# A change to a kernel

A Trainium2 kernel in Tile. Each change is traced through the code before it is run; then its result is given, and at the end why.

## The inputs

From the reference program:

~~~python
D_MODEL = 1024
BATCH = 1
SEQ = 1024
DEPTH = 1
MIX_WIDTH = D_MODEL
CONV_WIDTH = MIX_WIDTH // 2
CONV_GROUPS = 8
CONV_K = 3
RET_WIDTH = MIX_WIDTH - CONV_WIDTH
RET_HEADS = 4
RET_HEAD_DIM = RET_WIDTH // RET_HEADS
RET_CHUNK = 128
ROPE_BASE = 10000.0
D_FF = 4 * D_MODEL
NORM_EPS = 1e-6
IN_COLS = 3 * CONV_WIDTH + 4 * RET_WIDTH
kernel_name = "hymba_conv_retention_hybrid"
_drawn_inputs = setup_inputs
def setup_inputs(seed: int = 0) -> dict:
    key = jax.random.key(seed)
    ks = jax.random.split(key, 11)
    f32 = jnp.float32
    x = jax.random.normal(ks[0], (BATCH, SEQ, D_MODEL), f32)
    norm1_g = 1.0 + 0.05 * jax.random.normal(ks[1], (D_MODEL,), f32)
    w_in = jax.random.normal(ks[2], (D_MODEL, IN_COLS), f32) * D_MODEL ** -0.5
    conv_w = jax.random.normal(ks[3], (CONV_K, CONV_WIDTH), f32) * CONV_K ** -0.5
    conv_norm_g = 1.0 + 0.05 * jax.random.normal(ks[4], (CONV_WIDTH,), f32)
    ret_norm_g = 1.0 + 0.05 * jax.random.normal(ks[5], (RET_WIDTH,), f32)
    w_out = jax.random.normal(ks[6], (MIX_WIDTH, D_MODEL), f32) * MIX_WIDTH ** -0.5
    norm2_g = 1.0 + 0.05 * jax.random.normal(ks[7], (D_MODEL,), f32)
    w_up = jax.random.normal(ks[8], (D_MODEL, D_FF), f32) * D_MODEL ** -0.5
    w_down = jax.random.normal(ks[9], (D_FF, D_MODEL), f32) * D_FF ** -0.5
    final_norm_g = 1.0 + 0.05 * jax.random.normal(ks[10], (D_MODEL,), f32)
    return {"x": x, "norm1_g": norm1_g, "w_in": w_in, "conv_w": conv_w,
            "conv_norm_g": conv_norm_g, "ret_norm_g": ret_norm_g, "w_out": w_out,
            "norm2_g": norm2_g, "w_up": w_up, "w_down": w_down,
            "final_norm_g": final_norm_g}
def setup_inputs(seed=0):
    import zlib
    import numpy as np
    out = dict(_drawn_inputs(seed))
    spreads = {}
    factors = {'ret_norm_g': 3.195, 'conv_norm_g': 2.812}
    for name, (base, spread) in spreads.items():
        noise = np.random.default_rng([zlib.crc32(name.encode()), seed]).standard_normal(out[name].shape)
        drawn = base * np.exp(spread * noise) if base else spread * noise
        out[name] = __import__('jax').numpy.asarray(drawn.astype(out[name].dtype))
    for name, factor in factors.items():
        out[name] = (out[name] * factor).astype(out[name].dtype)
    return out
~~~

## The kernel

This version passes the check below.

~~~python
from contextlib import ExitStack
import numpy as np
import concourse.bass as bass
import concourse.tile as tile
from concourse import mybir
from concourse.masks import make_identity
from concourse._compat import with_exitstack
F32 = mybir.dt.float32
F32R = mybir.dt.float32r
AF = mybir.ActivationFunctionType
ALU = mybir.AluOpType
PSUM = bass.MemoryType.PSUM
P = 128
D = 1024
T = 1024
H = 512
KT = D // P
FF = 4096
NH = 4
NC_ = T // P
NBLK = FF // D
EPS = 1e-6
G1, G2, GF, CW, CG, RG = 0, 8, 16, 24, 36, 40
NSMALL = 44
IN_ORDER = [12, 13, 16, 17, 14, 15, 18, 19] + list(range(12)) + [20, 21, 22, 23]
@with_exitstack
def hybrid_layer(
    ctx: ExitStack,
    tc: tile.TileContext,
    xT: bass.AP,
    w_in: bass.AP,
    w_v: bass.AP,
    w_out: bass.AP,
    w_up: bass.AP,
    w_down: bass.AP,
    small: bass.AP,
    rope: bass.AP,
    decay: bass.AP,
    zeta: bass.AP,
    outT: bass.AP,
):
    nc = tc.nc
    act, dve, pool = nc.scalar, nc.vector, nc.gpsimd
    gammas = [1.0 - 2.0 ** (-5.0 - h) for h in range(NH)]
    cp = ctx.enter_context(tc.tile_pool(name="cp", bufs=1))
    big = ctx.enter_context(tc.tile_pool(name="big", bufs=40))
    wp = ctx.enter_context(tc.tile_pool(name="wp", bufs=2))
    tp = ctx.enter_context(tc.tile_pool(name="tp", bufs=5))
    pm = ctx.enter_context(tc.tile_pool(name="pm", bufs=4, space=PSUM))
    pr = ctx.enter_context(tc.tile_pool(name="pr", bufs=4, space=PSUM))
    mixer = ctx.enter_context(ExitStack())
    xp = mixer.enter_context(tc.tile_pool(name="xp", bufs=1))
    ctx.enter_context(tc.manual_schedule())
    n_ = [0]
    def nm(s):
        n_[0] += 1
        return f"{s}{n_[0]}"
    def unit(dt=F32, s="u"):
        return big.tile([P, T], dt, tag="u", name=nm(s))
    def tmp():
        return tp.tile([P, H], F32, tag="t", name=nm("t"))
    def whole(tag):
        return cp.tile([P, T], F32, tag=tag, name=nm(tag))
    def bank(pool_=None):
        return (pool_ or pm).tile([P, H], F32, tag="b", name=nm("b"))
    def f32(ap):
        return ap.bitcast(F32)
    hs = [slice(0, H), slice(H, T)]
    sm = cp.tile([P, NSMALL], F32, name="sm")
    nc.sync.dma_start(sm, small)
    xt = [unit(s="xt") for _ in range(KT)]
    wv = [unit(s="wv") for _ in range(KT // 2)]
    for k in range(KT):
        nc.sync.dma_start(xt[k][:, hs[0]], xT[k * P : (k + 1) * P, hs[0]])
        nc.sync.dma_start(wv[k // 2][:, hs[k % 2]], w_v[k * P : (k + 1) * P, :])
    for k in range(KT):
        nc.sync.dma_start(xt[k][:, hs[1]], xT[k * P : (k + 1) * P, hs[1]])
    stream = [w_in[f] for f in IN_ORDER] + [w_out[i] for i in range(KT)]
    for b in range(NBLK):
        stream += [w_up[b * KT + f] for f in range(KT)]
        stream += [w_down[b, i] for i in range(KT)]
    raws, parts = [], []
    def fetch_w():
        if stream:
            raw = wp.tile([P, KT, P], F32, tag="wr", name=nm("wr"))
            nc.sync.dma_start(raw, stream.pop(0))
            raws.append(raw)
    def split_w(raw, hi, lo):
        for c in (slice(0, 4), slice(4, 8)):
            act.copy(hi[:, c, :], raw[:, c, :])
            dve.tensor_sub(lo[:, c, :], raw[:, c, :], f32(hi[:, c, :]))
    def prepare_w():
        if raws:
            if len(stream) + len(raws) < KT - 1:
                hi = unit(F32R, "wdh").rearrange("p (a b) -> p a b", b=P)
                lo = unit(F32R, "wdl").rearrange("p (a b) -> p a b", b=P)
            else:
                hi = wp.tile([P, KT, P], F32R, tag="wh", name=nm("wh"))
                lo = wp.tile([P, KT, P], F32R, tag="wl", name=nm("wl"))
            split_w(raws.pop(0), hi, lo)
            parts.append((hi, lo))
            fetch_w()
    fetch_w()
    fetch_w()
    ones = cp.tile([P, P], F32, name="ones")
    dve.memset(ones, 1.0)
    onesr = cp.tile([P, P], F32R, name="onesr")
    dve.tensor_copy(onesr, ones)
    eps = cp.tile([P, 1], F32, name="eps")
    dve.memset(eps, EPS)
    blk = xp.tile([P, P], F32, name="blk")
    dve.memset(blk, 0.0)
    dve.memset(blk[0:64, 0:64], 1.0)
    dve.memset(blk[64:128, 64:128], 1.0)
    blkr = xp.tile([P, P], F32R, name="blkr")
    dve.tensor_copy(blkr, blk)
    ident = xp.tile([P, P], F32, name="ident")
    make_identity(nc, ident)
    def split_scaled(src, g, sl, hi, lo):
        act.activation(hi[:, sl], src[:, sl], AF.Copy, scale=g)
        dve.scalar_tensor_tensor(
            lo[:, sl], src[:, sl], g, f32(hi[:, sl]), ALU.mult, ALU.subtract
        )
    def add_square(ssq, src, sl, first):
        if first:
            act.square(ssq[:, sl], src[:, sl])
        else:
            t = tmp()
            n = sl.stop - sl.start
            act.square(t[:, :n], src[:, sl])
            pool.tensor_add(ssq[:, sl], ssq[:, sl], t[:, :n])
    uh = [unit(F32R, "uh") for _ in range(KT)]
    ul = [unit(F32R, "ul") for _ in range(KT)]
    vh = [unit(F32R, "vh") for _ in range(KT // 2)]
    vl = [unit(F32R, "vl") for _ in range(KT // 2)]
    ssq = whole("ssq")
    R = whole("R")
    for half, sl in enumerate(hs):
        for k in range(KT):
            split_scaled(xt[k], sm[:, G1 + k : G1 + k + 1], sl, uh[k], ul[k])
            if half == 0:
                vs = hs[k % 2]
                act.copy(vh[k // 2][:, vs], wv[k // 2][:, vs])
                dve.tensor_sub(vl[k // 2][:, vs], wv[k // 2][:, vs], f32(vh[k // 2][:, vs]))
            add_square(ssq, xt[k], sl, k == 0)
    prepare_w()
    dec = xp.tile([P, NH, P], F32, name="dec")
    nc.sync.dma_start(dec, decay)
    zxt = xp.tile([P, NH], F32, name="zxt")
    nc.sync.dma_start(zxt, zeta)
    ropes = [unit(s="rope") for _ in range(6)]
    for i, t in enumerate(ropes):
        nc.sync.dma_start(t, rope[i])
    def rnorm_tokens(ssq_, sl, R, pool_=pr):
        n = sl.stop - sl.start
        b = bank(pool_)
        nc.tensor.matmul(b[:, :n], ones, ssq_[:, sl], start=True, stop=True)
        t = tmp()
        act.activation(t[:, :n], b[:, :n], AF.Sqrt, bias=eps, scale=1.0 / D)
        dve.reciprocal(R[:, sl], t[:, :n])
    v = [unit(s="v") for _ in range(NC_ // 2)]
    rtok = cp.tile([P, NC_], F32, name="rtok")
    zr = xp.tile([P, NH, NC_], F32, name="zr")
    for half in range(2):
        vb = [bank(pr if half else pm) for _ in range(4)]
        for k in range(KT):
            vs = hs[k % 2]
            for a, b in ((uh, vh), (uh, vl), (ul, vh)):
                for i in range(4):
                    tsl = slice((half * 4 + i) * P, (half * 4 + i + 1) * P)
                    nc.tensor.matmul(
                        vb[i],
                        a[k][:, tsl],
                        b[k // 2][:, vs],
                        start=(k == 0 and a is uh and b is vh),
                        stop=(k == KT - 1 and a is ul),
                    )
            if half == 1 and k == 3:
                for sl in hs:
                    rnorm_tokens(ssq, sl, R, pm)
                for i in (0, 1, 4, 5, 2, 3):
                    pool.tensor_mul(ropes[i], ropes[i], R)
                for c, sl in ((0, hs[0]), (4, hs[1])):
                    t = tmp().rearrange("p (a b) -> p a b", b=P)
                    dve.tensor_mul(
                        t,
                        R[:, sl].rearrange("p (a b) -> p a b", b=P),
                        ident[:, None, :].to_broadcast([P, 4, P]),
                    )
                    dve.reduce_sum(rtok[:, c : c + 4], t, axis=mybir.AxisListType.X)
                for h in range(NH):
                    dve.tensor_scalar_mul(zr[:, h, :], rtok, zxt[:, h : h + 1])
        for i in range(4):
            c = half * 4 + i
            act.copy(v[c // 2][:, hs[c % 2]], vb[i])
    prepare_w()
    def project(w, rh, rl, segs=hs, korder=range(KT), mid={}):
        hi, lo = w
        out = [bank() for _ in segs]
        ks = list(korder)
        for n, k in enumerate(ks):
            if n in mid:
                mid[n]()
            for j, (a, r) in enumerate(((hi, rh), (hi, rl), (lo, rh))):
                for b, sl in zip(out, segs):
                    nc.tensor.matmul(
                        b[:, : sl.stop - sl.start],
                        a[:, k, :],
                        r[k][:, sl],
                        start=(n == 0 and j == 0),
                        stop=(n == len(ks) - 1 and j == 2),
                    )
        return out
    y_h = [None] * KT
    y_l = [None] * KT
    asked, begun, ending, y_ends = [], [], [], []
    def begin():
        while asked and 2 * len(begun) + len(ending) < 4:
            y, w, inv_n, done = asked.pop(0)
            sq = tmp()
            sh, slo = (xp.tile([P, H], F32R, tag="s", name=nm("s"), bufs=4) for _ in range(2))
            act.square(sq, y)
            act.copy(sh, sq)
            dve.tensor_sub(slo, sq, f32(sh))
            begun.append((w, sh, slo, inv_n, done))
    def sums():
        for w, sh, slo, inv_n, done in begun:
            b = bank(pr)
            nc.tensor.matmul(b, w, sh, start=True, stop=False)
            nc.tensor.matmul(b, w, slo, start=False, stop=True)
            rt = xp.tile([P, H], F32, tag="s", name=nm("r"), bufs=4)
            act.activation(rt, b, AF.Sqrt, bias=eps, scale=inv_n)
            ending.append((rt, done))
        begun.clear()
    def end():
        for rt, done in ending:
            dve.reciprocal(rt, rt)
        for rt, done in ending:
            done(rt)
        end_y()
        ending.clear()
    def put_y(idx, sl, yn):
        act.copy(y_h[idx][:, sl], yn)
        y_ends.append((y_l[idx][:, sl], yn, y_h[idx][:, sl]))
    def end_y():
        for lo, yn, hi in y_ends:
            dve.tensor_sub(lo, yn, f32(hi))
        y_ends.clear()
    def new_y(idx):
        if y_h[idx] is None:
            y_h[idx], y_l[idx] = unit(F32R, "yh"), unit(F32R, "yl")
    steps = []
    def step():
        while steps:
            try:
                next(steps[0])
                break
            except StopIteration:
                steps.pop(0)
    def tile_in(evac, more=False):
        z = project(parts.pop(0), uh, ul, mid={4: step, 7: sums} if more else {7: sums})
        prepare_w()
        evac(z)
        step()
        begin()
        end()
    def rot_tiles(ct, st):
        ac, as_ = unit(s="ac"), unit(s="as")
        def evac_a(A):
            for half, sl in enumerate(hs):
                dve.tensor_mul(ac[:, sl], A[half], ct[:, sl])
                dve.tensor_mul(as_[:, sl], A[half], st[:, sl])
        tile_in(evac_a, True)
        q = [unit(s="q") for _ in range(2)]
        def evac(B):
            for half, sl in enumerate(hs):
                t2, t3 = tmp(), tmp()
                dve.tensor_mul(t2, B[half], st[:, sl])
                dve.tensor_mul(t3, B[half], ct[:, sl])
                lo_, up_ = slice(0, 64), slice(64, 128)
                pool.tensor_sub(q[0][lo_, sl], ac[lo_, sl], t2[lo_])
                dve.tensor_sub(q[1][lo_, sl], ac[up_, sl], t2[up_])
                dve.tensor_add(q[0][up_, sl], t3[lo_], as_[lo_, sl])
                pool.tensor_add(q[1][up_, sl], t3[up_], as_[up_, sl])
        tile_in(evac, True)
        return q
    o_n = {}
    def gate_tile(h):
        g = unit(s="g")
        def evac(z):
            new_y(4 + h)
            t = [tmp(), tmp()]
            for half, sl in enumerate(hs):
                dve.tensor_mul(t[half], z[half], R[:, sl])
                act.activation(g[:, sl], t[half], AF.Silu)
            for half, sl in enumerate(hs):
                dve.scalar_tensor_tensor(
                    t[half], g[:, sl], sm[:, RG + h : RG + h + 1], o_n[h][:, sl],
                    ALU.mult, ALU.mult,
                )
                put_y(4 + h, sl, t[half])
            end_y()
        tile_in(evac)
    def retention(p, q, k):
        h0 = 2 * p
        S = None
        pend = None
        o = [unit(s="o") for _ in range(2)]
        for c in range(NC_ + 1):
            new = None
            if c < NC_:
                sl = slice(c * P, (c + 1) * P)
                bs = bank(pr)
                for j in range(2):
                    nc.tensor.matmul(
                        bs[:, j * P : (j + 1) * P], k[j][:, sl], q[j][:, sl], start=True, stop=True
                    )
                kz = None
                if c < NC_ - 1:
                    bt = bank(pr)
                    for j in range(2):
                        nc.tensor.transpose(bt[:, j * P : (j + 1) * P], k[j][:, sl], ident)
                sc = xp.tile([P, 2 * P], F32, tag="h", name=nm("h"), bufs=4)
                dve.scalar_tensor_tensor(
                    sc, bs[:, : 2 * P], rtok[:, c : c + 1],
                    dec[:, h0 : h0 + 2, :].rearrange("p a b -> p (a b)"), ALU.mult, ALU.mult,
                )
                if c < NC_ - 1:
                    kz = xp.tile([P, 2 * P], F32, tag="h", name=nm("h"), bufs=4)
                    for j in range(2):
                        act.activation(
                            kz[:, j * P : (j + 1) * P],
                            bt[:, j * P : (j + 1) * P],
                            AF.Copy,
                            scale=zr[:, h0 + j, c : c + 1],
                        )
                new = (c, sc, kz)
            if pend is not None:
                pc, sc, kz = pend
                psl = slice(pc * P, (pc + 1) * P)
                vt = v[pc // 2]
                v0 = (pc % 2) * H + h0 * P
                bo = bank(pr)
                for j in range(2):
                    js = slice(j * P, (j + 1) * P)
                    vj = vt[:, v0 + j * P : v0 + (j + 1) * P]
                    nc.tensor.matmul(bo[:, js], vj, sc[:, js], start=True, stop=(S is None))
                    if S is not None:
                        nc.tensor.matmul(bo[:, js], S[:, js], q[j][:, psl], start=False, stop=True)
                if kz is not None:
                    bk = bank(pr)
                    for j in range(2):
                        js = slice(j * P, (j + 1) * P)
                        vj = vt[:, v0 + j * P : v0 + (j + 1) * P]
                        nc.tensor.matmul(bk[:, js], kz[:, js], vj, start=True, stop=True)
                for j in range(2):
                    act.copy(o[j][:, psl], bo[:, j * P : (j + 1) * P])
                if kz is not None:
                    Sn = xp.tile([P, 2 * P], F32, tag="S", name=nm("S"), bufs=2)
                    if S is None:
                        dve.tensor_copy(Sn, bk[:, : 2 * P])
                    else:
                        for j in range(2):
                            js = slice(j * P, (j + 1) * P)
                            dve.scalar_tensor_tensor(
                                Sn[:, js], S[:, js], gammas[h0 + j] ** P, bk[:, js], ALU.mult, ALU.add
                            )
                    S = Sn
                if pc % 4 == 3:
                    half = pc // 4
                    for j in range(2):
                        def done(rt, j=j, half=half):
                            pool.tensor_mul(o[j][:, hs[half]], o[j][:, hs[half]], rt)
                            o_n[h0 + j] = o[j]
                        asked.append((o[j][:, hs[half]], onesr, 1.0 / P, done))
            pend = new
            yield
    def conv_tiles(i):
        a, cv = unit(s="a"), unit(s="cv")
        w = [sm[:, CW + 3 * i + j : CW + 3 * i + j + 1] for j in range(3)]
        def evac_c(z):
            for half, sl in enumerate(hs):
                dve.tensor_mul(a[:, sl], z[half], R[:, sl])
        def evac_h(z):
            for half, sl in enumerate(hs):
                t = tmp()
                dve.tensor_mul(t, z[half], R[:, sl])
                pool.tensor_mul(a[:, sl], a[:, sl], t)
            for sl in hs:
                act.activation(cv[:, sl], a[:, sl], AF.Copy, scale=w[2])
                for j in (1, 2):
                    to = slice(max(sl.start, j), sl.stop)
                    dve.scalar_tensor_tensor(
                        cv[:, to], a[:, to.start - j : to.stop - j], w[2 - j], cv[:, to],
                        ALU.mult, ALU.add,
                    )
        def evac_b(z):
            new_y(i)
            for half, sl in enumerate(hs):
                t = tmp()
                dve.tensor_mul(t, z[half], R[:, sl])
                pool.tensor_mul(a[:, sl], t, cv[:, sl])
                def done(rt, sl=sl):
                    yn = tmp()
                    dve.scalar_tensor_tensor(
                        yn, a[:, sl], sm[:, CG + i : CG + i + 1], rt, ALU.mult, ALU.mult
                    )
                    put_y(i, sl, yn)
                asked.append((a[:, sl], blkr, 1.0 / 64, done))
        for evac in (evac_c, evac_h, evac_b):
            tile_in(evac)
    q0 = rot_tiles(ropes[0], ropes[1])
    k0 = rot_tiles(ropes[4], ropes[5])
    steps.append(retention(0, q0, k0))
    q1 = rot_tiles(ropes[2], ropes[3])
    k1 = rot_tiles(ropes[4], ropes[5])
    steps.append(retention(1, q1, k1))
    for i in range(4):
        conv_tiles(i)
    for h in range(NH):
        gate_tile(h)
    assert not (steps and next(steps[0], 1) is None) and not asked and not begun
    x2 = [unit(s="x2") for _ in range(KT)]
    for i in range(KT):
        nc.sync.dma_start(x2[i], xT[i * P : (i + 1) * P, :])
    u2h = [unit(F32R, "u2h") for _ in range(KT)]
    u2l = [unit(F32R, "u2l") for _ in range(KT)]
    ssq2 = whole("ssq")
    for i in range(KT):
        z = project(parts.pop(0), y_h, y_l)
        for half, sl in enumerate(hs):
            dve.tensor_add(x2[i][:, sl], x2[i][:, sl], z[half])
            split_scaled(x2[i], sm[:, G2 + i : G2 + i + 1], sl, u2h[i], u2l[i])
            add_square(ssq2, x2[i], sl, i == 0)
        prepare_w()
    R2 = whole("R")
    mixer.close()
    def second_norm():
        for sl in hs:
            rnorm_tokens(ssq2, sl, R2)
    for b in range(NBLK):
        hh, hl = [], []
        for f in range(KT):
            z = project(parts.pop(0), u2h, u2l, mid={6: second_norm} if b == 0 and f == 0 else {})
            prepare_w()
            th, tl = unit(F32R, "hh"), unit(F32R, "hl")
            for half, sl in enumerate(hs):
                a = tmp()
                act.activation(a, z[half], AF.Relu)
                pool.tensor_mul(a, a, R2[:, sl])
                s = tmp()
                act.square(s, a)
                dve.tensor_copy(th[:, sl], s)
                dve.tensor_sub(tl[:, sl], s, f32(th[:, sl]))
            hh.append(th)
            hl.append(tl)
        if b < NBLK - 1:
            for i in range(KT):
                z = project(parts.pop(0), hh, hl)
                for half, sl in enumerate(hs):
                    dve.tensor_add(x2[i][:, sl], x2[i][:, sl], z[half])
                prepare_w()
    wd = []
    R3, ssq3 = whole("R"), whole("ssq")
    def finish(sl):
        rnorm_tokens(ssq3, sl, R3)
        for i in range(KT):
            dve.scalar_tensor_tensor(
                x2[i][:, sl], x2[i][:, sl], sm[:, GF + i : GF + i + 1], R3[:, sl],
                ALU.mult, ALU.mult,
            )
            nc.sync.dma_start(outT[i * P : (i + 1) * P, sl], x2[i][:, sl])
    last = None
    for sl in (slice(0, 512), slice(512, 768), slice(768, 1024)):
        n = sl.stop - sl.start
        for i in range(KT):
            if len(wd) == i:
                wd.append(parts.pop(0))
            z = project(wd[i], hh, hl, segs=[sl])[0]
            dve.tensor_add(x2[i][:, sl], x2[i][:, sl], z[:, :n])
            add_square(ssq3, x2[i], sl, i == 0)
            prepare_w()
            if i == 1 and last:
                finish(last)
        last = sl
    finish(last)
def _constants():
    half = P // 2
    inv = np.float32(1) / (10000.0 ** (np.arange(half) / half)).astype(np.float32)
    ang = (np.arange(T, dtype=np.float32)[None, :] * inv[:, None]).astype(np.float64)
    cos, sin = (np.tile(f(ang), (2, 1)) for f in (np.cos, np.sin))
    lg = np.log(1.0 - 2.0 ** (-5.0 - np.arange(NH)))
    i = np.arange(P)
    xi = np.exp(lg[:, None] * (np.arange(T) % P + 1.0)[None])
    xi = [np.repeat(xi[2 * p : 2 * p + 2], half, axis=0) for p in range(2)]
    rope = np.stack([cos * xi[0], sin * xi[0], cos * xi[1], sin * xi[1], cos, sin])
    scale = P**-0.5
    decay = np.where(
        (i[None, :] >= i[:, None])[:, None, :],
        np.exp(lg[None, :] * (-1.0 - i)[:, None])[:, :, None] * scale,
        0.0,
    )
    zeta = np.exp(lg[None, :] * (P - 1.0 - i)[:, None]) * scale
    return [np.ascontiguousarray(a, np.float32) for a in (rope, decay, zeta)]
def kernel(x, norm1_g, w_in, conv_w, conv_norm_g, ret_norm_g, w_out, norm2_g, w_up, w_down,
           final_norm_g):
    import concourse.bacc as bacc
    from concourse.bass_utils import run_bass_kernel_spmd
    def arr(a):
        return np.asarray(a)
    def cols(a, n):
        return arr(a).reshape(n, P).T
    def tiles(w, order):
        w = arr(w)
        return np.stack([w[:, o].reshape(-1, P, P).transpose(1, 0, 2) for o in order])
    wi = arr(w_in)
    r = np.arange(P)
    order = []
    for i in range(4):
        order += [H + i * P + r, 2 * H + i * P + r, i * P + r]
    half = np.arange(64)
    for base in (3 * H, 4 * H):
        for p in range(2):
            for part in range(2):
                order.append(
                    np.concatenate([base + (2 * p + j) * P + part * 64 + half for j in range(2)])
                )
    for i in range(4):
        order.append(6 * H + i * P + r)
    full = [i * P + r for i in range(KT)]
    wd = arr(w_down)
    small = np.concatenate(
        [
            cols(norm1_g, 8),
            cols(norm2_g, 8),
            cols(final_norm_g, 8),
            arr(conv_w).reshape(3, 4, P).transpose(2, 1, 0).reshape(P, 12),
            cols(conv_norm_g, 4),
            cols(ret_norm_g, 4),
        ],
        axis=1,
    )
    rope, decay, zeta = _constants()
    arrays = {
        "xT": arr(x)[0].T,
        "w_in_t": tiles(wi, order),
        "w_v": wi[:, 5 * H : 6 * H],
        "w_out_t": tiles(w_out, full),
        "w_up_t": tiles(w_up, [i * P + r for i in range(FF // P)]),
        "w_down_t": np.stack([tiles(wd[b * D : (b + 1) * D], full) for b in range(FF // D)]),
        "small": small,
        "rope": rope,
        "decay": decay,
        "zeta": zeta,
    }
    arrays = {k: np.ascontiguousarray(a) for k, a in arrays.items()}
    nc = bacc.Bacc(
        "TRN2", target_bir_lowering=False, num_devices=1, dynamic_dma_scratch_size=1024
    )
    args = [
        nc.dram_tensor(k, a.shape, mybir.dt.from_np(a.dtype), kind="ExternalInput").ap()
        for k, a in arrays.items()
    ]
    args.append(nc.dram_tensor("outT", (D, T), F32, kind="ExternalOutput").ap())
    with tile.TileContext(nc) as tc:
        hybrid_layer(tc, *args)
    res = run_bass_kernel_spmd(nc, [arrays], core_ids=[0])
    return np.ascontiguousarray(res.results[0]["outT"].T)[None]
~~~

## The check

Each version is built for the chip and then run in the instruction-level simulator with its race detector on. The run must end, and the outputs must be finite and agree with the reference within bounds. A version can fail by a data race, a semaphore race, a deadlock, NaN or inf, wrong values, a read of memory that it has not written, or a refusal by the build. The simulator fills memory that was never written with NaN and refuses most reads of bytes that still belong to an earlier tile. Tile gives a tile its slot at its first write; tiles of one tag take their slots in the order in which the code first writes them, while other ready work may be reordered; a deadlock over slots is found when the kernel is built.

## Change 1, to the kernel above

~~~diff
--- before.py
+++ after.py
@@ -18,8 +18,11 @@
 FF = 4096
 NH = 4
 NC_ = T // P
-NBLK = FF // D
+HB = 512
+NBLK = FF // HB
+NP_ = FF // (2 * P)
 EPS = 1e-6
+BLOCKS = ("11", "12", "21", "22")
 G1, G2, GF, CW, CG, RG = 0, 8, 16, 24, 36, 40
 NSMALL = 44
 IN_ORDER = [12, 13, 16, 17, 14, 15, 18, 19] + list(range(12)) + [20, 21, 22, 23]
@@ -44,8 +47,9 @@
     gammas = [1.0 - 2.0 ** (-5.0 - h) for h in range(NH)]
     cp = ctx.enter_context(tc.tile_pool(name="cp", bufs=1))
     big = ctx.enter_context(tc.tile_pool(name="big", bufs=40))
-    wp = ctx.enter_context(tc.tile_pool(name="wp", bufs=2))
-    tp = ctx.enter_context(tc.tile_pool(name="tp", bufs=5))
+    rw = ctx.enter_context(tc.tile_pool(name="rw", bufs=4))
+    wp = ctx.enter_context(tc.tile_pool(name="wp", bufs=4))
+    tp = ctx.enter_context(tc.tile_pool(name="tp", bufs=6))
     pm = ctx.enter_context(tc.tile_pool(name="pm", bufs=4, space=PSUM))
     pr = ctx.enter_context(tc.tile_pool(name="pr", bufs=4, space=PSUM))
     mixer = ctx.enter_context(ExitStack())
@@ -59,8 +63,6 @@
         return big.tile([P, T], dt, tag="u", name=nm(s))
     def tmp():
         return tp.tile([P, H], F32, tag="t", name=nm("t"))
-    def whole(tag):
-        return cp.tile([P, T], F32, tag=tag, name=nm(tag))
     def bank(pool_=None):
         return (pool_ or pm).tile([P, H], F32, tag="b", name=nm("b"))
     def f32(ap):
@@ -75,40 +77,56 @@
         nc.sync.dma_start(wv[k // 2][:, hs[k % 2]], w_v[k * P : (k + 1) * P, :])
     for k in range(KT):
         nc.sync.dma_start(xt[k][:, hs[1]], xT[k * P : (k + 1) * P, hs[1]])
-    stream = [w_in[f] for f in IN_ORDER] + [w_out[i] for i in range(KT)]
-    for b in range(NBLK):
-        stream += [w_up[b * KT + f] for f in range(KT)]
-        stream += [w_down[b, i] for i in range(KT)]
-    raws, parts = [], []
-    def fetch_w():
-        if stream:
-            raw = wp.tile([P, KT, P], F32, tag="wr", name=nm("wr"))
-            nc.sync.dma_start(raw, stream.pop(0))
+    feed = []
+    for f in IN_ORDER:
+        feed += [(w_in[f, c], rw) for c in range(2)]
+    for half in range(2):
+        for i in range(KT):
+            feed += [(w_out[i, c], rw) for c in range(2)]
+    raws, plan, parts = [], [], []
+    def fetch():
+        if feed:
+            src, pool_ = feed.pop(0)
+            raw = pool_.tile([P, 4, P], F32, tag="r", name=nm("r"))
+            nc.sync.dma_start(raw, src)
             raws.append(raw)
-    def split_w(raw, hi, lo):
-        for c in (slice(0, 4), slice(4, 8)):
-            act.copy(hi[:, c, :], raw[:, c, :])
-            dve.tensor_sub(lo[:, c, :], raw[:, c, :], f32(hi[:, c, :]))
-    def prepare_w():
-        if raws:
-            if len(stream) + len(raws) < KT - 1:
-                hi = unit(F32R, "wdh").rearrange("p (a b) -> p a b", b=P)
-                lo = unit(F32R, "wdl").rearrange("p (a b) -> p a b", b=P)
-            else:
-                hi = wp.tile([P, KT, P], F32R, tag="wh", name=nm("wh"))
-                lo = wp.tile([P, KT, P], F32R, tag="wl", name=nm("wl"))
-            split_w(raws.pop(0), hi, lo)
-            parts.append((hi, lo))
-            fetch_w()
-    fetch_w()
-    fetch_w()
+    def take():
+        raw = raws.pop(0)
+        fetch()
+        return raw
+    def split_piece(raw):
+        hi = wp.tile([P, 4, P], F32R, tag="wh", name=nm("wh"))
+        lo = wp.tile([P, 4, P], F32R, tag="wl", name=nm("wl"))
+        act.copy(hi, raw)
+        dve.tensor_sub(lo, raw, f32(hi))
+        return hi, lo
+    staged = []
+    def stage(n=1):
+        for _ in range(n):
+            if plan:
+                src, split = plan.pop(0)
+                staged.append((src(), split))
+    def prepare(n=1):
+        for _ in range(n):
+            if not staged:
+                stage()
+            if staged:
+                src, split = staged.pop(0)
+                parts.append(split(src))
+                if deep:
+                    stage()
+    plain = (take, split_piece)
+    deep = []
+    plan += [plain] * len(feed)
+    for _ in range(3):
+        fetch()
     ones = cp.tile([P, P], F32, name="ones")
     dve.memset(ones, 1.0)
-    onesr = cp.tile([P, P], F32R, name="onesr")
+    onesr = xp.tile([P, P], F32R, name="onesr")
     dve.tensor_copy(onesr, ones)
     eps = cp.tile([P, 1], F32, name="eps")
     dve.memset(eps, EPS)
-    blk = xp.tile([P, P], F32, name="blk")
+    blk = tmp()[:, :P]
     dve.memset(blk, 0.0)
     dve.memset(blk[0:64, 0:64], 1.0)
     dve.memset(blk[64:128, 64:128], 1.0)
@@ -133,8 +151,8 @@
     ul = [unit(F32R, "ul") for _ in range(KT)]
     vh = [unit(F32R, "vh") for _ in range(KT // 2)]
     vl = [unit(F32R, "vl") for _ in range(KT // 2)]
-    ssq = whole("ssq")
-    R = whole("R")
+    ssq = xp.tile([P, T], F32, name="ssq")
+    R = xp.tile([P, T], F32, name="R")
     for half, sl in enumerate(hs):
         for k in range(KT):
             split_scaled(xt[k], sm[:, G1 + k : G1 + k + 1], sl, uh[k], ul[k])
@@ -143,7 +161,7 @@
                 act.copy(vh[k // 2][:, vs], wv[k // 2][:, vs])
                 dve.tensor_sub(vl[k // 2][:, vs], wv[k // 2][:, vs], f32(vh[k // 2][:, vs]))
             add_square(ssq, xt[k], sl, k == 0)
-    prepare_w()
+    prepare(2)
     dec = xp.tile([P, NH, P], F32, name="dec")
     nc.sync.dma_start(dec, decay)
     zxt = xp.tile([P, NH], F32, name="zxt")
@@ -193,23 +211,29 @@
         for i in range(4):
             c = half * 4 + i
             act.copy(v[c // 2][:, hs[c % 2]], vb[i])
-    prepare_w()
-    def project(w, rh, rl, segs=hs, korder=range(KT), mid={}):
-        hi, lo = w
-        out = [bank() for _ in segs]
-        ks = list(korder)
-        for n, k in enumerate(ks):
-            if n in mid:
-                mid[n]()
-            for j, (a, r) in enumerate(((hi, rh), (hi, rl), (lo, rh))):
-                for b, sl in zip(out, segs):
-                    nc.tensor.matmul(
-                        b[:, : sl.stop - sl.start],
-                        a[:, k, :],
-                        r[k][:, sl],
-                        start=(n == 0 and j == 0),
-                        stop=(n == len(ks) - 1 and j == 2),
-                    )
+    prepare(2)
+    def mm(piece, banks, rhs, start, stop, ks=range(4)):
+        hi, lo = piece
+        ops = [(a, r, k) for k in ks for a, r in ((hi, 0), (hi, 1), (lo, 0))]
+        for i, (a, r, k) in enumerate(ops):
+            for n, b in enumerate(banks):
+                nc.tensor.matmul(
+                    b, a[:, k, :], rhs(n, k)[r],
+                    start=(start and i == 0), stop=(stop and i == len(ops) - 1),
+                )
+    def project(rh, rl, half=(), mid=()):
+        out = [bank() for _ in hs]
+        for c in range(2):
+            mm(
+                parts.pop(0), out,
+                lambda n, k: (rh[4 * c + k][:, hs[n]], rl[4 * c + k][:, hs[n]]),
+                c == 0, c == 1,
+            )
+            if c == 0:
+                for f in half:
+                    f()
+        for f in mid:
+            f()
         return out
     y_h = [None] * KT
     y_l = [None] * KT
@@ -258,8 +282,8 @@
             except StopIteration:
                 steps.pop(0)
     def tile_in(evac, more=False):
-        z = project(parts.pop(0), uh, ul, mid={4: step, 7: sums} if more else {7: sums})
-        prepare_w()
+        z = project(uh, ul, [step] if more else [], [sums])
+        prepare(2)
         evac(z)
         step()
         begin()
@@ -423,67 +447,346 @@
     x2 = [unit(s="x2") for _ in range(KT)]
     for i in range(KT):
         nc.sync.dma_start(x2[i], xT[i * P : (i + 1) * P, :])
-    u2h = [unit(F32R, "u2h") for _ in range(KT)]
-    u2l = [unit(F32R, "u2l") for _ in range(KT)]
-    ssq2 = whole("ssq")
-    for i in range(KT):
-        z = project(parts.pop(0), y_h, y_l)
-        for half, sl in enumerate(hs):
-            dve.tensor_add(x2[i][:, sl], x2[i][:, sl], z[half])
-            split_scaled(x2[i], sm[:, G2 + i : G2 + i + 1], sl, u2h[i], u2l[i])
-            add_square(ssq2, x2[i], sl, i == 0)
-        prepare_w()
-    R2 = whole("R")
+    un = [None] * KT
     mixer.close()
-    def second_norm():
-        for sl in hs:
-            rnorm_tokens(ssq2, sl, R2)
+    hp = ctx.enter_context(tc.tile_pool(name="hp", bufs=4))
+    rv = ctx.enter_context(tc.tile_pool(name="rv", bufs=3))
+    st = ctx.enter_context(tc.tile_pool(name="st", bufs=2))
+    def square_into(ssq, src, first):
+        n = src.shape[-1]
+        if first:
+            act.square(ssq[:, :n], src)
+        else:
+            t = tmp()
+            act.square(t[:, :n], src)
+            pool.tensor_add(ssq[:, :n], ssq[:, :n], t[:, :n])
+    def rnorm(sums_, r):
+        n = r.shape[-1]
+        b = bank(pr)
+        for i, q in enumerate(sums_):
+            nc.tensor.matmul(b[:, :n], ones, q, start=(i == 0), stop=(i == len(sums_) - 1))
+        t = tmp()
+        act.activation(t[:, :n], b[:, :n], AF.Sqrt, bias=eps, scale=1.0 / D)
+        dve.reciprocal(r, t[:, :n])
+    U = {}
+    def put_hi(name, j, src):
+        u = unit(F32R, "U")
+        act.copy(u[:, :H], src)
+        U.setdefault(name, [None] * 4)[j] = (u[:, :H], u[:, H:])
+    def put_lo(name, j, src, eng=dve):
+        hi, lo = U[name][j]
+        eng.tensor_sub(lo, src, f32(hi))
+    def put_block(name, j, src):
+        put_hi(name, j, src)
+        put_lo(name, j, src)
+    r_half = [None, None]
+    def norm_half(half, ssq):
+        r_half[half] = ssq[:, :H]
+        rnorm([ssq[:, :H], ssq[:, H:]], r_half[half])
+    def normed(k, half, eng):
+        eng.tensor_mul(un[k][:, hs[half]], un[k][:, hs[half]], r_half[half])
+    def out_tile(i, half, ssq):
+        sl = hs[half]
+        b = bank()
+        for c in range(2):
+            mm(
+                parts.pop(0), [b],
+                lambda n, k: (y_h[4 * c + k][:, sl], y_l[4 * c + k][:, sl]),
+                c == 0, c == 1,
+            )
+        prepare(2)
+        dve.tensor_add(x2[i][:, sl], x2[i][:, sl], b)
+        if i < KT - 1:
+            square_into(ssq[:, :H], x2[i][:, sl], i == 0)
+        else:
+            act.square(ssq[:, H:], x2[i][:, sl])
+        if un[i] is None:
+            un[i] = unit(s="un")
+        act.activation(un[i][:, sl], x2[i][:, sl], AF.Copy, scale=sm[:, G2 + i : G2 + i + 1])
+    EARLY = 2
+    order0, order1 = (5, 6, 7, 4, 3), (1, 2, 5, 6, 7, 4, 3)
+    def pair_plan(p, order):
+        s_ = {}
+        def get(name):
+            if name not in s_:
+                s_[name] = take()
+            return s_[name]
+        def s1():
+            if "s1" not in s_:
+                a21, a22 = get("21"), get("22")
+                s_["s1"] = st.tile([P, 4, P], F32, tag="s", name=nm("s"))
+                pool.tensor_add(s_["s1"], a21, a22)
+            return s_["s1"]
+        def s3():
+            if "s3" not in s_:
+                pool.tensor_sub(get("21"), get("11"), get("21"))
+                s_["s3"] = get("21")
+            return s_["s3"]
+        def s2():
+            if "s2" not in s_:
+                pool.tensor_sub(get("11"), get("22"), s3())
+                s_["s2"] = get("11")
+            return s_["s2"]
+        def s4():
+            pool.tensor_sub(get("12"), get("12"), s2())
+            return get("12")
+        src = {
+            1: lambda: get("11"), 2: lambda: get("12"), 3: s4, 4: lambda: get("22"),
+            5: s1, 6: s2, 7: s3,
+        }
+        return [(src[n], split_piece) for n in order]
+    def feed_pair(p, names):
+        for n in names:
+            feed.append((w_up[p, BLOCKS.index(n)], rv if n in ("11", "12") else rw))
+    for p in range(EARLY):
+        feed_pair(p, ("11", "12"))
+        plan += [plain, plain]
+    for names in (("21", "22"), ("11",), ("12",)):
+        for p in range(EARLY):
+            feed_pair(p, names)
+    plan += [x for xs in zip(*(pair_plan(p, order0) for p in range(EARLY))) for x in xs]
     for b in range(NBLK):
-        hh, hl = [], []
-        for f in range(KT):
-            z = project(parts.pop(0), u2h, u2l, mid={6: second_norm} if b == 0 and f == 0 else {})
-            prepare_w()
-            th, tl = unit(F32R, "hh"), unit(F32R, "hl")
+        for p in (2 * b, 2 * b + 1):
+            if p >= EARLY:
+                feed_pair(p, ("11", "12", "21", "22"))
+                plan += pair_plan(p, order1)
+        if b < NBLK - 1:
+            feed += [(w_down[b, i], rw) for i in range(KT)]
+            plan += [plain] * KT
+    def last_piece(raw):
+        u = unit(F32R, "wd").rearrange("p (c a b) -> p c a b", a=4, b=P)
+        act.copy(u[:, 0], raw)
+        dve.tensor_sub(u[:, 1], raw, f32(u[:, 0]))
+        return u[:, 0], u[:, 1]
+    feed += [(w_down[NBLK - 1, i], rw) for i in range(KT)]
+    plan += [(take, last_piece)] * KT
+    for half in range(2):
+        ssq2 = hp.tile([P, T], F32, tag="u", name=nm("ssq"))
+        for i in range(KT):
+            if half == 1:
+                if i == 1:
+                    norm_half(0, ssq_first)
+                for j in ((), (0,), (1,), (2,), (3,), (4,), (5, 6), (7,))[i]:
+                    normed(j, 0, dve)
+                    put_block("11" if j < 4 else "21", j % 4, un[j][:, hs[0]])
+            out_tile(i, half, ssq2)
+        ssq_first = ssq2
+    deep.append(1)
+    stage(2)
+    hid = {}
+    def new_hid(p):
+        for m in (2 * p, 2 * p + 1):
+            hid[m] = (hp.tile([P, T], F32R, tag="u", name=nm("hh")), unit(F32R, "hl"))
+    def put_hid(m, half, c, soon=False):
+        hi, lo = (t[:, hs[half]] for t in hid[m])
+        if soon:
+            dve.scalar_tensor_tensor(c, c, 0.0, c, ALU.max, ALU.mult)
+        else:
+            act.activation(c, c, AF.Relu)
+            act.square(c, c)
+        act.copy(hi, c)
+        owed.append(lambda: dve.tensor_sub(lo, c, f32(hi)))
+    owed = []
+    def pay():
+        while owed:
+            owed.pop(0)()
+    def product(n):
+        name = {1: "11", 2: "21", 3: "22", 4: "t4", 5: "t1", 6: "t2", 7: "t3"}[n]
+        b = bank((pm, pr)[n % 2])
+        mm(parts.pop(0), [b], lambda _, k: U[name][k], True, True)
+        pay()
+        return b
+    def add(a, b):
+        t = tmp()
+        dve.tensor_add(t, a, b)
+        return t
+    def first_products(p):
+        b = product(1)
+        p1 = tmp()
+        act.copy(p1, b)
+        prepare()
+        b = product(2)
+        new_hid(p)
+        c = add(p1, b)
+        prepare()
+        put_hid(2 * p, 0, c)
+        return p1
+    class Pair:
+        def __init__(self, p, p1):
+            self.p, self.acc = p, p1
+        def go(self, n):
+            self.take(n, product(n))
+        def take(self, n, b):
+            p, acc = self.p, self.acc
+            ready = None
+            if n == 5:
+                self.b5 = b
+            if n in (6, 7, 4):
+                dve.tensor_add(acc, acc, b)
+            if n == 6:
+                self.u4 = add(acc, self.b5)
+            if n == 7:
+                ready = (2 * p + 1, 1, add(acc, self.b5))
+            if n == 3:
+                dve.tensor_add(self.u4, self.u4, b)
+                ready = (2 * p, 1, self.u4)
+            if n == 4:
+                ready = (2 * p + 1, 0, acc)
+            soon = p % 2 and n in (4, 3)
+            if not soon:
+                prepare()
+            if ready:
+                put_hid(*ready, soon)
+            if soon:
+                prepare()
+    early, sums2 = [], []
+    for p in range(EARLY):
+        b = product(1)
+        p1 = tmp()
+        act.copy(p1, b)
+        early.append(Pair(p, p1))
+        if p == 0:
+            norm_half(1, ssq2)
+            prepare()
+        b = product(2)
+        if p == 0:
+            prepare()
+        sums2.append((p, p1, b))
+    lo_, hi_ = hs
+    sums1 = []
+    def first_sums():
+        for p, p1, b in sums2:
+            new_hid(p)
+            sums1.append((2 * p, 0, add(p1, b)))
+    def t1():
+        for j in range(4):
+            normed(j, 1, dve)
+            pool.tensor_sub(un[j][:, lo_], un[j][:, hi_], un[j][:, lo_])
+            put_hi("t1", j, un[j][:, lo_])
+        for j in range(4):
+            normed(4 + j, 1, dve)
+            put_lo("t1", j, un[j][:, lo_])
+    def t2():
+        for j in range(4):
+            dve.tensor_sub(un[j][:, lo_], un[4 + j][:, hi_], un[j][:, lo_])
+            put_hi("t2", j, un[j][:, lo_])
+            if j:
+                put_lo("t2", j - 1, un[j - 1][:, lo_])
+        put_lo("t2", 3, un[3][:, lo_])
+    def t3():
+        for j in range(4):
+            pool.tensor_sub(un[j][:, hi_], un[4 + j][:, hi_], un[j][:, hi_])
+            put_block("t3", j, un[j][:, hi_])
+        for j in range(4):
+            pool.tensor_sub(un[4 + j][:, lo_], un[4 + j][:, lo_], un[j][:, lo_])
+    def t4():
+        for j in range(4):
+            put_block("t4", j, un[4 + j][:, lo_])
+            put_hi("22", j, un[4 + j][:, hi_])
+            put_lo("22", j, un[4 + j][:, hi_], pool)
+    t1()
+    prepare(2)
+    for n, then in ((5, t2), (6, t3), (7, t4), (4, None), (3, None)):
+        bs = [product(n) for _ in early]
+        if n == 6:
+            first_sums()
+        if then:
+            then()
+        pay()
+        for pair, b in zip(early, bs):
+            pair.take(n, b)
+        if n == 6:
+            for c in sums1:
+                put_hid(*c)
+    for b in range(NBLK):
+        for p in (2 * b, 2 * b + 1):
+            if p >= EARLY:
+                pair = Pair(p, first_products(p))
+                for n in order1[2:]:
+                    pair.go(n)
+        if b == NBLK - 1:
+            break
+        hk = [hid[4 * b + k] for k in range(4)]
+        def rhs(n, k):
+            return hk[k][0][:, hs[n]], hk[k][1][:, hs[n]]
+        for i in range(KT):
+            if i < 2:
+                if i == 0:
+                    ws = [parts.pop(0), parts.pop(0)]
+                    zs = [[bank(q) for _ in hs] for q in (pr, pm)]
+                    for w, z in zip(ws, zs):
+                        mm(w, z, rhs, True, False, (1, 3) if b == 0 else (0, 1, 3))
+                    pay()
+                mm(ws[i], zs[i], rhs, False, True, (0, 2) if b == 0 else (2,))
+                z = zs[i]
+            else:
+                z = [bank() for _ in hs]
+                mm(parts.pop(0), z, rhs, True, True)
+            prepare()
             for half, sl in enumerate(hs):
-                a = tmp()
-                act.activation(a, z[half], AF.Relu)
-                pool.tensor_mul(a, a, R2[:, sl])
-                s = tmp()
-                act.square(s, a)
-                dve.tensor_copy(th[:, sl], s)
-                dve.tensor_sub(tl[:, sl], s, f32(th[:, sl]))
-            hh.append(th)
-            hl.append(tl)
-        if b < NBLK - 1:
-            for i in range(KT):
-                z = project(parts.pop(0), hh, hl)
-                for half, sl in enumerate(hs):
-                    dve.tensor_add(x2[i][:, sl], x2[i][:, sl], z[half])
-                prepare_w()
+                dve.tensor_add(x2[i][:, sl], x2[i][:, sl], z[half])
+    hk = [hid[4 * b + k] for k in range(4)]
+    pay()
     wd = []
-    R3, ssq3 = whole("R"), whole("ssq")
-    def finish(sl):
-        rnorm_tokens(ssq3, sl, R3)
-        for i in range(KT):
-            dve.scalar_tensor_tensor(
-                x2[i][:, sl], x2[i][:, sl], sm[:, GF + i : GF + i + 1], R3[:, sl],
-                ALU.mult, ALU.mult,
-            )
-            nc.sync.dma_start(outT[i * P : (i + 1) * P, sl], x2[i][:, sl])
+    ssq3, R3 = unit(s="ssq"), unit(s="R3")
+    finishing = []
+    def finish(sl, sums_, out):
+        n = sl.stop - sl.start
+        G = T // n
+        rnorm(sums_, R3[:, sl])
+        r = R3[:, sl][:, None, :]
+        def scale(g, eng):
+            o3 = out[g].rearrange("p (a b) -> p a b", b=n)
+            eng.tensor_mul(o3, o3, r.to_broadcast([P, G, n]))
+            dst = outT[g * G * P : (g + 1) * G * P, sl].rearrange("(a p) b -> p a b", p=P)
+            nc.sync.dma_start(dst, o3)
+        finishing.extend(
+            lambda g=g: scale(g, pool if g == 1 else dve) for g in range(len(out))
+        )
     last = None
     for sl in (slice(0, 512), slice(512, 768), slice(768, 1024)):
         n = sl.stop - sl.start
+        G = T // n
+        out = []
         for i in range(KT):
             if len(wd) == i:
                 wd.append(parts.pop(0))
-            z = project(wd[i], hh, hl, segs=[sl])[0]
-            dve.tensor_add(x2[i][:, sl], x2[i][:, sl], z[:, :n])
-            add_square(ssq3, x2[i], sl, i == 0)
-            prepare_w()
-            if i == 1 and last:
-                finish(last)
-        last = sl
-    finish(last)
+            z = bank((pm, pr)[i % 2])[:, :n]
+            def rhs(_, k):
+                return hk[k][0][:, sl], hk[k][1][:, sl]
+            if n == H and i == 0:
+                mm(wd[0], [z], rhs, True, False, (0, 1))
+                wd.append(parts.pop(0))
+                z1 = bank(pr)
+                mm(wd[1], [z1], rhs, True, False, (0, 1))
+                mm(wd[0], [z], rhs, False, True, (3, 2))
+            elif n == H and i == 1:
+                z = z1
+                mm(wd[1], [z], rhs, False, True, (3, 2))
+            else:
+                mm(wd[i], [z], rhs, True, True)
+            prepare()
+            x = x2[i][:, sl]
+            dve.tensor_add(x, x, z)
+            if i < KT - 1:
+                square_into(ssq3[:, sl], x, i == 0)
+            else:
+                sq = tmp()[:, :n]
+                act.square(sq, x)
+            if i % G == 0:
+                out.append(unit(s="out"))
+            act.activation(
+                out[-1][:, (i % G) * n : (i % G + 1) * n], x, AF.Copy,
+                scale=sm[:, GF + i : GF + i + 1],
+            )
+            if i == 3 and last:
+                finish(*last)
+            elif finishing:
+                finishing.pop(0)()
+        last = (sl, [ssq3[:, sl], sq], out)
+    finish(*last)
+    while finishing:
+        finishing.pop(0)()
 def _constants():
     half = P // 2
     inv = np.float32(1) / (10000.0 ** (np.arange(half) / half)).astype(np.float32)
@@ -510,9 +813,9 @@
         return np.asarray(a)
     def cols(a, n):
         return arr(a).reshape(n, P).T
-    def tiles(w, order):
+    def pieces(w, order):
         w = arr(w)
-        return np.stack([w[:, o].reshape(-1, P, P).transpose(1, 0, 2) for o in order])
+        return np.stack([w[:, o].reshape(-1, 4, P, P).transpose(0, 2, 1, 3) for o in order])
     wi = arr(w_in)
     r = np.arange(P)
     order = []
@@ -543,11 +846,13 @@
     rope, decay, zeta = _constants()
     arrays = {
         "xT": arr(x)[0].T,
-        "w_in_t": tiles(wi, order),
+        "w_in_t": pieces(wi, order),
         "w_v": wi[:, 5 * H : 6 * H],
-        "w_out_t": tiles(w_out, full),
-        "w_up_t": tiles(w_up, [i * P + r for i in range(FF // P)]),
-        "w_down_t": np.stack([tiles(wd[b * D : (b + 1) * D], full) for b in range(FF // D)]),
+        "w_out_t": pieces(w_out, full),
+        "w_up_t": pieces(w_up, [i * P + r for i in range(FF // P)]).reshape(NP_, 4, P, 4, P),
+        "w_down_t": np.stack(
+            [pieces(wd[b * HB : (b + 1) * HB], full)[:, 0] for b in range(NBLK)]
+        ),
         "small": small,
         "rope": rope,
         "decay": decay,
~~~

### Trace

1. The diff in order.
- Constants: `HB=512`, `NBLK=8`, `NP_=16`, `BLOCKS`.
- Pools: `rw` 4 bufs, `wp` 4 bufs of half-size pieces, `tp` 6; `whole` is gone; `ssq`, `R`, `onesr` move to `xp`; `blk` is a `tmp()`.
- Weights: `fetch`/`take`/`stage`/`prepare` over `feed` and `plan`.
- `mm` and `project` work on two pieces of four k tiles.
- `w_out` is run per token half; `hp`, `rv`, `st` open after `mixer.close()`.
- The up projection becomes seven products per pair of feature tiles.
- The down projection uses 512-row blocks; the final norm uses `ssq3`, `R3`, `out` units.
- The host repacks the weights with `pieces`.

2. Does it fit? Bytes per partition, with 32-byte padding: `big` 163840, `rw` 8192, `wp` 2·4·2048=16384, `tp` 12288, `cp` 192+512+32+32=768. Sum 201472. `xp`: `onesr`, `blkr`, `ident` 1536; `ssq`, `R` 8192; `dec` 2048; `zxt` 32; `zr` 128; "s" 8192; "h" 4096; "S" 2048; total 26272. First phase 227744. Second phase: `hp` 16384 + `rv` 6144 + `st` 4096 = 26624, total 228096. The Trainium skill's SBUF page gives 224 KiB active, 229376; with the kernel's scratch of 1024 that leaves 228352. It fits by 256 bytes, if the scratch is all that is reserved.

3. Host layouts. `w[:, o]` is [1024,128], reshaped to [2,4,128,128] and transposed to [2,P,4,P]; `w_in[f, c]` is [P,4,P], matching `raw`. `w_up` reshaped to (16,4,...) has index 2·f'+c, so "12" is feature tile 2p, K half 1. `w_down[b, i]` has rows b·512+k·128, which matches `hid[4 * b + k]`.

4. The product algebra. With A the weight blocks and B the input: `s1`=A21+A22; `s3`=A11−A21; `s2`=A22−s3=A21+A22−A11; `s4`=A12−s2. `t1`=B12−B11; `t2`=B22−t1; `t3`=B22−B12; `t4`=B21−t2, so P4 enters with plus. `take`: n=6 gives acc=P1+P6, u4=acc+P5; n=7 gives acc+P7, C22=acc+P5; n=4 gives C21; n=3 completes C12. Destinations (2p+1,1), (2p+1,0), (2p,1) agree. The in-place `s3` overwrites "21" only after `s1` has read it, since 5 is before 6 in both orders. For `order0` A11 and A12 are fed a second time.

5. Do takes match the feed? Early: 11,12,11,12 plain. Then 21_0,22_0,21_1,22_1 for the two `s1`; 11_0,11_1 for `s2`; 12_0,12_1 for `s4`. The feed is that order. Later pairs take 11,12,21,22, as fed.

6. Part counts. `prepare(2)` twice gives 4 parts; each project or out tile uses 2 and refills 2. After `w_out` the four are 11_0,12_0,11_1,12_1. Early products use 4 and make 2 (5_0,5_1); `prepare(2)` adds 6_0,6_1. Every `take` adds one. The `wp` rotation of 4 holds: a refill follows the matmuls it waits for.

7. Is there a slot cycle on `rw`/`rv`? With `deep`, two staged raws and three fetched ones exceed four `rw` slots, so a DMA is written in the code before the split that frees its slot. That split reads an older raw, and nothing before it on ACT or DVE needs the waiting DMA's data. In `rv`, after 11_0',11_1',12_0', the load of 12_1' waits for `s4` of pair 0, which needs 12_0', already loaded. Load wd0 is queued behind it and needs 21_0's slot, freed by the split for 7. For pair 3, 12_3 waits for pair 2's `s4`; its inputs 12_2, 22_2 precede it on the queue. No cycle. `st` holds two `s1`, enough for both early pairs.

8. The 40 units. In the second `w_out` half: `x2` 8, `un` 8, `y` 16, `U` "11" and "21" 8: exactly 40. `y` is then freed: 24. t1, t2, t3 bring 36; two `hl` 38; `un[0..3]` end in `t3`: 34. `t4` adds 8 and frees 4: 38; two more `hl`: 40. Steady state is 28 `U` + 8 + 4 = 40. Does `last_piece` fit? wd0 is prepared after product 6 of pair 15, when "11", "21", t1, t2 are past their last use: 16 free. Later `out`, `ssq3`, `R3` fit among the released ones.

9. Temporaries among the early pairs: two `p1`, two `first_sums` results, two `u4`: six, equal to `tp`. The C22 pair waits for the `first_sums` results, whose last read is paid in `product(7)`, earlier in the code. No cycle.

10. PSUM. Product 2 leaves two `pm` banks held; the two products 6 use the other two; `first_sums` reads the first pair. The two `b5` banks in `pr` plus two of product 7 make four; product 3 comes after `b5`'s last read. Down: `zs` uses two `pr`, two `pm`. In the products and the down sums each group has its own bank, so `start` clears nothing foreign. In the last phase the unused `bank(pr)` at i=1 is never written and takes no slot.

11. Are `un` values overwritten too soon? `put_lo("t1", ...)` precedes `t2`'s write of `un[j][:, lo_]`. "11" and "21" are split before `t1` and `t3` change them. Half 0 is normalised for 0..7 by the tuple list; half 1 inside `t1`, before `t2` needs B22. `rnorm` overwrites `ssq[:, :H]` only after the matmul read it, and `ssq[:, H:]` is written at i=7.

12. Owed low parts. For b=0 the first down matmuls read k 1 and 3, whose lows were all paid by `product(3)`; `pay()` precedes k 0 and 2. For b>0, k 2 alone is owed and is read after `pay()`. The last block pays first. `hp` has four slots; the second `ssq` tile ends in `t1`, the first before it, and the next block's `hh` follows the down matmuls.

13. Engine operands. Pool ops touch only SBUF; each DVE add has at most one PSUM input. `scalar_tensor_tensor(c, c, 0.0, c, max, mult)` gives relu squared. Normalising before relu is equal, as R is positive.

14. Final norm. `square_into` covers i 0..6 and `sq` i=7; `rnorm` accumulates both. `finish` for segment 0 at i=3 queues 4 scales, popped at i 4..7; segment 1 queues two. `out[g]` holds tiles g·G+a, and the `dst` rearrange agrees. Columns of `ssq3` and `R3` are disjoint per segment.

15. Weighing. No fault was found. The tightest places are the 256-byte margin, exact use of 40 units, and the fetch ahead of its slot; the riskiest new access is the `rv` load of 12_1', closed by `pool.tensor_sub(get("12"), get("12"), s2())` of pair 0 needing only earlier loads. The forecast is a pass, with a small residue for space or a build deadlock.

Verdict before the run: it passes the check (chance of passing: 83 in 100).

### Result

The version passed the check.

## Why change 1 passed

A near version deadlocked:

~~~text
DeadlockException: Deadlock detected!
Tile r789_3923 (needed by I-3924, InstDMACopy from kernel.py::91) is waiting for a slot of tag 'r' of pool 'rw' (bufs=4); all of that tag's slots are held by r730_3665, r771_3849, r775_3859, r785_3911.
Tile t786_3917 (needed by I-3918, InstTensorTensor from kernel.py::600) is waiting for a slot of tag 't' of pool 'tp' (bufs=5); all of that tag's slots are held by t721_3633, t732_3681, t768_3843, t772_3853, t782_3905.
If the tiles on a line above must be live at the same time, raise bufs= for their tag or give some of them another tag.
  line 866, in kernel: with tile.TileContext(nc) as tc:
~~~

From that version to this one (the hunks that bear on the fault; 6 others are left out):

~~~diff
--- before.py
+++ after.py
@@ -50,5 +50,5 @@
     rw = ctx.enter_context(tc.tile_pool(name="rw", bufs=4))
     wp = ctx.enter_context(tc.tile_pool(name="wp", bufs=4))
-    tp = ctx.enter_context(tc.tile_pool(name="tp", bufs=5))
+    tp = ctx.enter_context(tc.tile_pool(name="tp", bufs=6))
     pm = ctx.enter_context(tc.tile_pool(name="pm", bufs=4, space=PSUM))
     pr = ctx.enter_context(tc.tile_pool(name="pr", bufs=4, space=PSUM))
@@ -653,8 +654,9 @@
         sums2.append((p, p1, b))
     lo_, hi_ = hs
+    sums1 = []
     def first_sums():
         for p, p1, b in sums2:
             new_hid(p)
-            put_hid(2 * p, 0, add(p1, b))
+            sums1.append((2 * p, 0, add(p1, b)))
     def t1():
         for j in range(4):
@@ -695,4 +696,7 @@
         for pair, b in zip(early, bs):
             pair.take(n, b)
+        if n == 6:
+            for c in sums1:
+                put_hid(*c)
     for b in range(NBLK):
         for p in (2 * b, 2 * b + 1):
~~~

The easiest place to break is the count of `tag="t"` tiles while two early pairs run side by side. At product 7 the two `p1`, the two `self.u4` and the two results of `add(acc, self.b5)` in `ready` are live: six. `name="tp", bufs=6` holds them.

The near version had `bufs=5`. Its message says t786_3917 waits while five tiles hold the slots. Counting names (`wh`, `wl` and `r` lie between t782 and t786), t782 is likely pair 0's product 7 result and t786 pair 1's; t768 and t772 are likely the `u4` tiles, t721 and t732 the `p1` tiles. t782 is last read by the owed `dve.tensor_sub`, which the next `product(4)` pays, after pair 1's `dve.tensor_add`. The `p1` and `u4` tiles are needed until products 4 and 3. So no slot can free. The waiting `r789` is likely a consequence: the splits that would free an `rw` slot stand behind that add.

This version also moves the `put_hid` of the first sums after the takes of product 6. Two `p1`, two sums and two `u4` then make six as well, and `pay()` in `product(7)` releases the sums before the product 7 adds. The slot rule comes from the task's statement and the message; the counts come from the code.

On a chip. No chip run of this version is shown, and a pass in the simulator leaves that open.

The trace in hindsight. The forecast was right. Step 9 decided it: it counted six temporaries at product 6 and saw that the C22 adds wait only for sums paid in `product(7)`. It did not spell out the second peak of six at product 7 (two `p1`, two `u4`, two C22 results), the one the near run failed on. The result settles the doubts about the 256-byte margin, the exact use of 40 units and the `rw`/`rv` fetch order, as far as build and simulator go. Step 2 rested on a guess that only the 1024-byte scratch is reserved.

To carry over. When a change runs two chains side by side on one tag, count the live tiles at each stage, including those whose last read is a deferred instruction, and, where the live tiles hold all of the tag's slots, check that a read which frees one is issued before the next tile of the tag is first written.
